# A change to a kernel

A Trainium2 kernel in raw Bass. Each change is traced through the code before it is run; then its result is given, and at the end why.

## The inputs

From the reference program:

~~~python
D_MODEL = 1024
BATCH = 1
SEQ = 256
DEPTH = 1
N_MIXERS = 4
CHUNK = 64
CONV_K = 5
PLE_DIM = 256
GDN_QK_HEADS = 8
GDN_V_HEADS = 16
GDN_HEAD_DIM = 128
GDN_KEY_WIDTH = GDN_QK_HEADS * GDN_HEAD_DIM
GDN_VAL_WIDTH = GDN_V_HEADS * GDN_HEAD_DIM
GDN_CONV_CH = 2 * GDN_KEY_WIDTH + GDN_VAL_WIDTH
GDN_IN = GDN_CONV_CH + GDN_VAL_WIDTH + 4 * GDN_V_HEADS
M2_D_INNER = 2 * D_MODEL
M2_HEAD_DIM = 64
M2_HEADS = M2_D_INNER // M2_HEAD_DIM
M2_GROUPS = 4
M2_HEADS_PER_GROUP = M2_HEADS // M2_GROUPS
M2_STATE = 128
M2_CONV_CH = M2_D_INNER + 2 * M2_GROUPS * M2_STATE
M2_IN = M2_D_INNER + M2_CONV_CH + 2 * M2_HEADS
HG_EXPAND = 128
HG_HEADS = D_MODEL // HG_EXPAND
HG_WIDTH = HG_HEADS * HG_EXPAND
HG_IN = 5 * HG_WIDTH
GLA_HEADS = 4
GLA_KEY_WIDTH = D_MODEL // 2
GLA_VAL_WIDTH = D_MODEL
GLA_K = GLA_KEY_WIDTH // GLA_HEADS
GLA_V = GLA_VAL_WIDTH // GLA_HEADS
GLA_GATE_RANK = 16
GLA_GATE_TEMP = 16.0
GLA_IN = 2 * GLA_KEY_WIDTH + 2 * GLA_VAL_WIDTH + 2 * GLA_GATE_RANK
def setup_inputs(seed=0):
    out = dict(first_inputs(seed))
    for name, value in second_inputs(seed + 1).items():
        if name != "x":
            out[name + "_2"] = value
    return out
def setup_inputs(seed=0):
    import zlib
    import numpy as np
    out = dict(_drawn_inputs(seed))
    spreads = {}
    factors = {'gdn_norm_w': 2.805,
     'moe_b_group': 8.0,
     'moe_b_router': 4.663,
     'e_norm_2': 2.729,
     'e_g_head_2': 4.725,
     'e_s_pool_2': 5.519,
     'o_norm_2': 3.845,
     'o_g_kv_2': 8.0,
     'o_g_q_2': 8.0,
     'o_g_k_2': 8.0}
    for name, (base, spread) in spreads.items():
        noise = np.random.default_rng([zlib.crc32(name.encode()), seed]).standard_normal(out[name].shape)
        drawn = base * np.exp(spread * noise) if base else spread * noise
        out[name] = jnp.asarray(drawn.astype(out[name].dtype))
    for name, factor in factors.items():
        out[name] = (out[name] * factor).astype(out[name].dtype)
    return out
~~~

## The kernel

This version passes the check below. Parts that the changes do not touch are left out, as marked.

~~~python
import numpy as np
import concourse.bass as bass
from concourse import mybir
F32 = mybir.dt.float32
ALU = mybir.AluOpType
ACT = mybir.ActivationFunctionType
AX, AXY = mybir.AxisListType.X, mybir.AxisListType.XY
P = 128
T = 256
NT = T // P
D = 1024
KT = D // P
UC = 256
QKH, VH, HD = 8, 16, 128
REP = VH // QKH
TAPS = 5
# ... lines 17 to 20 left out
CH, CD = 16, 64
IH, IDIM = 4, 64
CAP = 32
# ... lines 24 to 26 left out
OUT_BANKS = (0, 1, 3, 4)
RING = (6, 7, 8, 9, 10, 11, 12, 13, 14, 15, 16, 17, 5, 0, 1, 2, 3, 4)
SEL = 64
# ... lines 30 to 36 stand in the diff
U_GDN = 0
U_GOUT = U_GDN + 3 * QKH
U_MOE = U_GOUT + 8
# ... lines 40 to 53 left out
    def up(self):
        self.n += self.step
        return self.sem, self.step
# ... lines 57 to 77 left out
def constants():
# ... lines 79 to 86 left out
    def level(b):
        def before(u, v):
            return (u // (2 * b) == v // (2 * b)) & ((u // b) % 2 == 0) & ((v // b) % 2 == 1)
        return np.stack([ordered(before, w) for w in (0, 0, 1, 1)], 1)
# ... lines 91 to 99 left out
    far = near + (np.log(np.maximum(dist, 1).astype(np.float32) / np.float32(near))
                  / np.float32(np.log(MAXDIST / near)) * np.float32(BUCKETS - near)).astype(np.int32)
    bucket = np.where(dist < near, dist, np.minimum(far, BUCKETS - 1))
    onehot = np.zeros((P, 2 * T))
    onehot[bucket, np.arange(2 * T)] = 1
    common = {
        "ident": eye, "ones": np.ones((P, P)), "upto_all": i <= j,
        "columns": np.tile(np.array([1e-6, 1e-5, 0.5 * -np.log(HD), 1.0, -1.0, 0, 0, 0]), (P, 1)),
        "places": np.tile(np.arange(1, CAP + 1), (P, 1)),
        "rank4": np.tile(np.arange(4, 0, -1), (P, NT)), "rank8": np.tile(np.arange(8, 0, -1), (P, NT)),
    }
    delta = {
# ... lines 112 to 118 stand in the diff
    return {"common": flat(common), "delta": flat(delta), "late": flat(late), "pool": flat({"window": window})}
def const_map(group):
    at, out = 0, {}
    for k, v in constants()[group].items():
        out[k] = (at, v.shape[1])
        at += v.shape[1]
    return out, at
class Build:
    def __init__(self, nc, ins, out):
# ... lines 128 to 132 left out
        self.ps = nc.alloc_psum_tensor("ps", [P, 8, 512], F32)
# ... lines 134 to 136 left out
        self.bias_rows = nc.dram_tensor("bias_rows", (CH, 2 * T), F32, kind="Internal").ap()
# ... lines 138 to 160 left out
    def bank(self, b, n=512, at=0):
        return self.ps[:, b, at:at + n]
# ... lines 163 to 168 left out
    def slot(self, s):
        if s < 6:
            return self.slots[:, s]
        if s < NSLOT - 2:
            at = ARENA - (NSLOT - 2 - s) * KT * UC
# ... lines 174 to 176 left out
    def flat(self, s):
        return self.slot(s).rearrange("p a b -> p (a b)")
# ... lines 179 to 183 left out
    def project(self, lhs, units, halves, emptied=None, slots=(0, 1, 2, 3)):
        M, groups, done = self.nc.tensor, 4 // halves, []
# ... lines 186 to 201 left out
        M = self.nc.tensor
# ... lines 203 to 211 left out
    def turn_scalar(self, dst, ktiles, banks, turned, kept, scale=None):
        A, n = self.nc.scalar, len(banks)
# ... lines 214 to 222 left out
    def gdn(self):
        al, g, new = self.alloc, Place(), self.signals.of
        H2, M8 = P // 2, [P, 2, 4, P // 2]
# ... lines 226 to 232 left out
        g.eg = al("eg", [P, 2, 2, 2, VH])
        g.xp = al("xp", [P, KT, T])
        g.raw = al("raw", [P, 4, T + TAPS - 1])
# ... lines 236 to 242 stand in the diff
        g.vtm = [al(f"vtm{b}", [P, 2, REP, P]) for b in range(2)]
        g.zr, g.os = (al(n, [P, 2, REP, P]) for n in ("zr", "os"))
        g.o, g.zs = ([al(f"{n}{b}", [P, 2, REP, P]) for b in range(2)] for n in ("o", "zs"))
        g.S, g.U2 = al("S", [P, 2, REP, P]), al("U2", [P, 2, REP, P])
        g.R, g.U = al("R", [P, REP, P]), al("U", [P, REP, P])
# ... lines 248 to 267 stand in the diff
            new("DVE", n) for n in ("raw_cleared", "gate_s1", "gate_abs", "gate_g", "gates_done", "qk_taps", "v_taps", "qk_convolved", "v_convolved",
                                    "squared", "unit_keys", "decay_barred", "a_made", "w_step", "w_made",
                                    "attn_made", "x_made", "state_kept", "rows_left", "queries_out", "out_summed",
# ... lines 271 to 277 stand in the diff
        self.gdn_vector(g)
        self.gdn_gpsimd(g)
    def gdn_sync(self, g):
# ... lines 281 to 284 left out
        for dst, name in ((g.alog, "gdn_a_log"), (g.dtb, "gdn_dt_bias")):
            SP.dma_start(dst[:, :], I[name].rearrange("a d h -> a (d h)").to_broadcast([P, 32])).then_inc(
# ... lines 287 to 306 left out
        self.fill(3, U_GOUT + 5)
        self.fill(4, U_GOUT + 7)
    def chunks(self, a, cc):
# ... lines 310 to 317 stand in the diff
        def project_half(h, j, part):
            s, n = j // 2, j % 2
            if part == 0:
# ... lines 321 to 325 left out
                if j < 2 and h > 1:
                    M.wait_ge(*g.z_kept(2 * (h - 2) + n + 1))
                if j in (2, 3):
                    M.wait_ge(*(g.qk_kept(2 * (h + 1) + n + 1) if h + 1 < QKH else g.z_kept(2 * (h - 1) + n + 1)))
# ... lines 330 to 338 left out
            if part == 1:
                q.then_inc(*(self.multiplied[s] if n == 1 else (g.q_done, g.v0_done, g.z0_done)[s]).up())
        def decay_rows(h):
            M.wait_ge(*g.spread(h + 1))
            if h > 0:
                M.wait_ge(*(g.norm_ln(1) if h == 1 else g.v_kept(h - 1)))
# ... lines 345 to 377 stand in the diff
            for z in (1, 0):
                for x in range(2):
                    q = M.matmul(ps[hx[x], 6, (1 - z) * 256:(2 - z) * 256], g.cv[h % 3][:, z, chunk(x, cc)],
                                 g.S[:, w ^ x, :, :].rearrange("p v e -> p (v e)"), start=True, stop=True,
                                 skip_group_check=True)
            q.then_inc(*g.reads.up())
        def solve(h, n):
# ... lines 385 to 390 stand in the diff
            else:
                M.wait_ge(*g.r_made(3 * h + n))
                M.wait_ge(*g.o_made(4 * h + n))
            for v in range(REP):
                for x in range(2):
                    rhs = g.vtm[h % 2][hx[x], cc, v, :] if n == 0 else g.R[hx[x], v, :]
                    q = M.matmul(ps[hx[x], 7, v * P:(v + 1) * P], g.W[h % 3][hx[x], cc, 2 * w + v], rhs, start=True,
                                 stop=True, skip_group_check=True)
            q.then_inc(*g.us.up())
        def attend(h, n):
            cc, w = g.step[n]
            M.wait_ge(*g.u_kept(4 * h + n + 1))
            M.wait_ge(*g.u2_kept(3 * h + min(n + 1, 3)))
# ... lines 404 to 408 left out
        def add_state(h, n):
# ... lines 410 to 414 left out
            M.wait_ge(*g.k_kept(h + 1))
            M.matmul(bank(6), g.ktm[h % 2][:, cc, :], g.U2[:, :, :, :].rearrange("p x v e -> p (x v e)"), start=True,
                     stop=True).then_inc(*g.adds.up())
        def unit_sums(h):
# ... lines 419 to 422 left out
        def turn_v(h):
            M.wait_ge(*g.v_silu(h + 1))
            M.wait_ge(*(self.y_made(2 * (h - 2) + 2) if h > 1 else g.norm_ln(h + 2)))
# ... lines 426 to 428 left out
            q.then_inc(*g.v_turned.up())
        def keys(h):
            cv = g.cv[h % 3]
            M.wait_ge(*g.unit(h + 1))
            if h > 0:
                M.wait_ge(*g.y_kept(5 * h))
            for cc in range(2):
                M.transpose(bank(3, P, cc * P), cv[:, 1, tile(cc)], ident)
            for cc in range(2):
                for x in range(2):
                    kq = cv[:, :, chunk(x, cc)][:, ::-1]
                    q = M.matmul(ps[hx[x], 3, 256 + cc * P:256 + (cc + 1) * P], cv[:, 1, chunk(x, cc)], kq, start=True,
                                 stop=True, skip_group_check=True)
            q.then_inc(*g.keys.up())
        def turn_out(h):
            M.wait_ge(*g.o_scaled(h + 1))
            if h + 3 < QKH:
                M.wait_ge(*g.norm_ln(h + 4))
            else:
                M.wait_ge(*(g.v_kept(h + 2) if h + 2 <= QKH else self.y_made(2 * (QKH - 1))))
            for cc in range(2):
# ... lines 450 to 464 stand in the diff
                q = M.matmul(bank(2, 64, cc * 64), g.xp[:, k, tile(cc)], g.wab[:, k, :],
                             start=(k == 0), stop=(k == KT - 1), skip_group_check=True)
        q.then_inc(*g.gates.up())
# ... lines 468 to 473 left out
        for w in range(2):
            for x in range(2):
                for cc in range(2):
                    M.matmul(ps[hx[x], 3, (cc * 2 + w) * VH:(cc * 2 + w + 1) * VH], upto[hx[x], w ^ x],
                             g.g[hx[x], cc, w ^ x, :], start=True, stop=True, skip_group_check=True)
                    M.matmul(ps[hx[x], 4, (cc * 2 + w) * VH:(cc * 2 + w + 1) * VH], behind[hx[x], w ^ x],
                             g.g[hx[x], cc, w ^ x, :], start=True, stop=True, skip_group_check=True)
        for x in range(2):
            q = M.matmul(bank(5 + x, 64), c["ones"][hx[x], :], g.g[hx[x], :, :, :].rearrange("p a d h -> p (a d h)"),
                         start=True, stop=True, skip_group_check=True)
        q.then_inc(*g.sums.up())
        decay_rows(0)
        for j in range(2):
            for part in range(2):
# ... lines 488 to 495 stand in the diff
                level_y(h, 1)
            if step:
                solve(h - 1, 0)
            if ahead:
                decay_rows(h + 1)
            if level:
# ... lines 502 to 567 left out
            if level:
                level_z(h, 5)
            if ahead:
                keys(h + 1)
# ... lines 572 to 577 left out
            if last:
                self.out_part(2, 3)
            if step:
# ... lines 581 to 588 stand in the diff
                project_half(h + 2, 1, 1)
            if last:
                for part in range(4):
# ... lines 592 to 605 left out
    def out_part(self, cg, part):
        M, s, t = self.nc.tensor, OUT_SLOTS[0][cg], part // 2
        if part == 0:
            M.wait_ge(*self.arrived[s](self.multiplied[s].n + 1))
        if part % 2 == 0 and cg % 2 == 0:
            M.wait_ge(*self.out_free[2 * t + cg // 2])
# ... lines 612 to 617 left out
        M, s = self.nc.tensor, OUT_SLOTS[1][cg]
# ... lines 619 to 627 left out
    def gdn_scalar(self, g):
        A, bank, two, col, ps, hx = self.nc.scalar, self.bank, self.two, self.col, self.ps, g.halves
        def decay(h, cc):
# ... lines 631 to 633 left out
            for m in range(4 * cc, 4 * cc + 4):
                d = g.dm[:, m // 4, m % 4]
                q = A.activation(d, d, ACT.Exp, bias=g.bias[:, m // 4, m % 4 // 2, 2 * h + m % 2:2 * h + m % 2 + 1])
            q.then_inc(*g.decays.up())
        def keep_qk(h, j):
            A.wait_ge(*(g.q_done(h + 1) if j == 0 else self.multiplied[0](h + 1)))
            if h > 0:
                A.wait_ge(*g.qk_conv(2 * (h - 1) + j + 1))
            A.activation(g.raw[:, j, 2:2 + T], bank(j, T), ACT.Copy).then_inc(*g.qk_kept.up())
        def keep_vr(h, j):
            A.wait_ge(*(g.v0_done(h + 1) if j == 0 else self.multiplied[1](h + 1)))
            if h > 0:
                A.wait_ge(*g.v_conv(2 * (h - 1) + j + 1))
            A.activation(g.raw[:, 2 + j, 2:2 + T], bank(j, T), ACT.Copy).then_inc(*g.vr_kept.up())
        def keep_y(h, l):
# ... lines 649 to 655 stand in the diff
            A.activation(g.U[:, :, :], two(7, 256), ACT.Copy).then_inc(*g.u_kept.up())
            if n < 3:
                if h == 0 and n == 0:
                    A.wait_ge(*g.cleared2(1))
                for x in range(2):
                    for v in range(REP):
                        q = A.activation(g.U2[hx[x], x, v, :], ps[hx[x], 7, v * P:(v + 1) * P], ACT.Copy,
                                         scale=g.ss[hx[x], cc, w, 2 * h + v:2 * h + v + 1])
                q.then_inc(*g.u2_kept.up())
# ... lines 665 to 667 left out
        def silu_v(h):
            A.wait_ge(*g.v_conv(2 * h + 2))
            if h > 0:
                A.wait_ge(*g.v_turned(h))
# ... lines 672 to 675 left out
        def silu_z(h):
            A.wait_ge(*g.z_kept(2 * h + 2))
# ... lines 678 to 680 left out
        def unit(h):
            n = h - 3
            A.wait_ge(*g.unit_sums(h + 1))
# ... lines 684 to 686 left out
            A.activation(g.rn[:, :, :], two(2), ACT.Ln, bias=col(0)).then_inc(*g.norm_ln.up())
            if n >= 0:
                out_ln(n)
            A.wait_ge(*g.norm_ln(h + 1))
            A.activation(g.rn[:, 0], g.rn[:, 0], ACT.Exp, scale=-0.5, bias=col(2))
            A.activation(g.rn[:, 1], g.rn[:, 1], ACT.Exp, scale=-0.5).then_inc(*g.norms.up())
            if n >= 0:
                out_exp(n)
        def keep_z(h, cc):
            A.wait_ge(*(g.z0_done(h + 1) if cc == 0 else self.multiplied[2](h + 1)))
            if h > 0:
                A.wait_ge(*g.z_silu(h))
            A.activation(g.zr[:, cc], two(cc, UC), ACT.Copy).then_inc(*g.z_kept.up())
        def keep_v(h):
            A.wait_ge(*g.v_turned(h + 1))
            A.activation(g.vtm[h % 2][:, :, :, :].rearrange("p c v e -> p (c v e)"), bank(2), ACT.Copy).then_inc(
                *g.v_kept.up())
        def keep_k(h):
            A.wait_ge(*g.attn_made(h + 1))
            A.activation(g.ktm[h % 2][:, :, :], two(3, 2 * P), ACT.Copy).then_inc(*g.k_kept.up())
        def out_squares(h):
# ... lines 708 to 710 left out
            for cc in range(2):
                for v in range(REP):
                    n = 2 * cc + v
                    if n > 0 or h > 0:
                        A.wait_ge(*g.out_squares(4 * h + n))
                    A.activation(g.junk[:, :], g.o[h % 2][:, cc, v, :], ACT.Square, accum_out=g.ost[:, n:n + 1]).then_inc(
                        *g.out_squares.up())
        def out_ln(h):
            A.wait_ge(*g.out_squares(4 * h + 4))
            A.activation(g.ost[:, :], g.ost[:, :], ACT.Ln, scale=1.0 / HD, bias=col(0)).then_inc(*g.out_ln.up())
        def out_exp(h):
            A.wait_ge(*g.out_ln(h + 1))
            A.activation(g.ost[:, :], g.ost[:, :], ACT.Exp, scale=-0.5).then_inc(*g.out_norms.up())
        def keep_out(h):
            A.wait_ge(*g.o_turned(h + 1))
            src = bank(2).rearrange("p (c v x i) -> p c v x i", c=2, v=REP, x=2)
            y = self.yt[:, 2 * h:2 * h + 2, :]
# ... lines 728 to 736 stand in the diff
        A.activation(g.s2[:, :, :], g.s2[:, :, :], ACT.Exp, scale=-1.0).then_inc(*g.gate_exps.up())
        A.wait_ge(*g.gate_exps(1))
        A.activation(g.s2[:, :, :], g.s2[:, :, :], ACT.Ln, bias=1.0).then_inc(*g.gate_ln.up())
# ... lines 740 to 742 left out
        A.wait_ge(*g.sums(1))
        pair = lambda a: a.rearrange("p c w h -> p (c w h)")
        A.activation(pair(g.cum), bank(3, 64), ACT.Copy).then_inc(*g.gate_kept.up())
# ... lines 746 to 750 left out
        silu(0)
        unit(0)
        decay(0, 0)
# ... lines 754 to 760 stand in the diff
            if level:
                keep_y(h, 1)
            if step:
                keep_u(h - 1, 0)
            if h > 1:
                out_squares(h - 2)
            if level:
                keep_vr(h, 0)
                keep_y(h, 2)
            if ahead:
# ... lines 771 to 780 left out
            else:
                out_ln(h - 2)
                out_exp(h - 2)
            if level:
# ... lines 785 to 788 left out
            if ahead:
                decay(h + 1, 1)
            if level:
# ... lines 792 to 797 stand in the diff
                keep_qk(h + 2, 0)
# ... lines 799 to 805 stand in the diff
            if h + 2 < QKH:
                keep_qk(h + 2, 1)
        out_squares(QKH - 1)
        out_ln(QKH - 1)
        out_exp(QKH - 1)
        keep_out(QKH - 1)
    def gdn_vector(self, g):
        V, bank, ps, hx, c = self.nc.vector, self.bank, self.ps, g.halves, self.c
        flat = lambda a: a.rearrange("p a b i -> p (a b i)")
        by_cc = lambda a: a.rearrange("p a b i -> p a (b i)")
        eights = lambda a: a.rearrange("p a b i -> p (a b) i")
        wide = lambda n: self.c[n].unsqueeze(1).to_broadcast([P, 2, 256])
        def bars(h):
            V.wait_ge(*g.rows(h + 1))
            if h > 0:
                V.wait_ge(*g.attn_made(h))
            V.tensor_tensor(by_cc(g.dm), bank(2).rearrange("p (a n) -> p a n", a=2), wide("bars"),
                            ALU.subtract).then_inc(*g.barred.up())
        def conv(h, pair, tap):
# ... lines 825 to 829 left out
            for s in (2 * pair, 2 * pair + 1):
                src, w = g.raw[:, s, tap:tap + T], g.cw[:, h, s * TAPS + tap:s * TAPS + tap + 1]
                if tap == 0:
                    V.tensor_scalar(g.cn[:, s], src, w, None, ALU.mult).then_inc(*g.taps[pair].up())
# ... lines 834 to 837 left out
        def squares(h):
            V.wait_ge(*g.qk_silu(h + 1))
            if h > 0:
                V.wait_ge(*g.unit_sums(h))
            V.tensor_tensor(g.sq[:, :, :], g.cn[:, 0:2], g.cn[:, 0:2], ALU.mult).then_inc(*g.squared.up())
        def apply_unit(h):
            V.wait_ge(*g.norms(h + 1))
# ... lines 845 to 850 left out
        def key_product(h, z):
            kq = bank(3, 256, 256).rearrange("p (a z i) -> p a z i", a=2, z=2)
            return kq[:, :, z].unsqueeze(2).to_broadcast([P, 2, 4, 64])
        def triangles(h):
# ... lines 855 to 886 stand in the diff
            for v in range(REP):
                q = V.scalar_tensor_tensor(g.R[:, v, :], ps[:, 6, v * P:(v + 1) * P],
                                           g.neg[:, cc, w, 2 * h + v:2 * h + v + 1], g.vtm[h % 2][:, cc, v, :],
# ... lines 890 to 919 left out
        def out(h, n):
            cc, w = g.step[n]
            V.wait_ge(*g.avs(4 * h + n + 1))
            o, src = g.o[h % 2][:, cc].rearrange("p v e -> p (v e)"), bank(7, 256, 256)
            if n == 0:
                if h > 1:
                    V.wait_ge(*g.o_scaled(h - 1))
                V.tensor_copy(o, src).then_inc(*g.o_made.up())
            else:
                V.wait_ge(*g.oq_made(3 * h + n))
                V.tensor_tensor(o, o, src, ALU.add).then_inc(*g.o_made.up())
        def out_scale(h):
            V.wait_ge(*g.out_norms(h + 1))
            V.wait_ge(*g.z_silu(h + 1))
            if h > 0:
                V.wait_ge(*g.o_turned(h))
# ... lines 936 to 941 left out
        V.wait_ge(*g.gates(1))
# ... lines 943 to 951 left out
        V.scalar_tensor_tensor(g.s1[:, :, 32:64], g.s1[:, :, 32:64], 0.0, g.s2[:, :, 32:64], ALU.min,
                               ALU.subtract).then_inc(*g.gate_s1.up())
        V.wait_ge(*g.gate_s1(2))
        V.scalar_tensor_tensor(g.g[:, :, :, :].rearrange("p c d h -> p c (d h)"), g.s1[:, :, 0:32], -1.0,
                               g.alog[:, :].unsqueeze(1).to_broadcast([P, 2, 32]), ALU.mult, ALU.mult).then_inc(
# ... lines 957 to 959 left out
        V.tensor_copy(g.lb[hx[1]], lb[hx[1]][:, :, ::-1]).then_inc(*g.gate_g.up())
        V.wait_ge(*g.sums(1))
# ... lines 962 to 965 left out
        V.tensor_tensor(pair(g.bias), pair(g.lb), pair(g.cum), ALU.subtract)
# ... lines 967 to 971 left out
        bars(0)
        squares(0)
# ... lines 974 to 979 stand in the diff
                conv(h + 1, 0, 0)
                conv(h + 1, 0, 1)
                bars(h + 1)
            if level:
                update(h, 1)
            if ahead:
# ... lines 986 to 989 left out
            if ahead:
# ... lines 991 to 1008 left out
            if ahead:
# ... lines 1010 to 1012 left out
            if level:
                conv(h, 1, 2)
                update(h, 4)
# ... lines 1016 to 1018 left out
                out(h - 1, 2)
            if level:
# ... lines 1021 to 1034 stand in the diff
        by_cc = lambda a: a.rearrange("p a b i -> p a (b i)")
        def spread(h):
            if h > 0:
                G.wait_ge(*g.rows(h))
            eye = self.c["eye2"].unsqueeze(1).unsqueeze(1).to_broadcast([P, 4, 2, 64])
            G.tensor_tensor(g.D[:, :, :, :].rearrange("p a (w v) i -> p (a w) v i", w=2), eye,
                            g.cum[:, :, :, 2 * h:2 * h + 2].rearrange("p a w v -> p (a w) v").unsqueeze(3).to_broadcast(
# ... lines 1042 to 1061 stand in the diff
    def moe(self):
        al, g, new = self.alloc, Place(), self.signals.of
        self.top = 0
        NG, FT = GROUPS + EXPERTS, HID // P
        g.rows = al("rows", [P, 2, D])
# ... lines 1067 to 1123 left out
    def moe_sync(self, g):
# ... lines 1125 to 1127 left out
        SP.dma_start(g.br[:, :], I["b_route"].to_broadcast([P, GROUPS + EXPERTS])).then_inc(*g.loaded.up())
        for at, name in ((0, "ln_g"), (1, "ln_b")):
            SP.dma_start(g.rows[:, at], I[name][0, 0:1].to_broadcast([P, D])).then_inc(*g.loaded.up())
# ... lines 1131 to 1136 left out
        for at, name in ((0, "ln_g"), (1, "ln_b")):
            SP.dma_start(g.rows[:, at], I[name][0, 1:2].to_broadcast([P, D])).then_inc(*g.loaded.up())
# ... lines 1139 to 1143 left out
        M, bank, c = self.nc.tensor, self.bank, self.c
# ... lines 1145 to 1235 left out
    def moe_scalar(self, g):
        A = self.nc.scalar
# ... lines 1238 to 1245 left out
        A.activation(g.xg[:, 0:4], g.half(0), ACT.Copy).then_inc(*g.xg_a.up())
        for i in range(STEPS):
# ... lines 1248 to 1252 left out
            A.activation(g.swt[:, :, :], self.bank(3, T).rearrange("p (t s) -> p t s", t=NT), ACT.Copy).then_inc(
                *g.swt_kept.up())
            if i + 1 < STEPS:
                A.wait_ge(*g.gathered_a(i + 2))
                A.activation(g.xg[:, 0:4], g.half(0), ACT.Copy).then_inc(*g.xg_a.up())
            A.wait_ge(*g.h_turned(i + 1))
            A.activation(g.ht[:, :, :], self.bank(3, 2 * P, 2 * P).rearrange("p (f s) -> p f s", f=2),
                         ACT.Copy).then_inc(*g.ht_kept.up())
# ... lines 1261 to 1263 left out
            A.activation(g.og[:, 0:512], self.bank(0), ACT.Copy).then_inc(*g.og_a.up())
        A.activation(self.warm[:, 1:2], self.col(3), ACT.Ln)
    def norm_scalar(self, g, stats, ready, n):
        A, var = self.nc.scalar, stats[:, :, 13:14]
        A.wait_ge(*ready)
        A.activation(var, var, ACT.Ln, bias=self.col(1)).then_inc(*g.var_ln.up())
        A.wait_ge(*g.var_ln(n + 1))
        A.activation(var, var, ACT.Exp, scale=-0.5).then_inc(*g.var_exp.up())
    def norm_vector(self, g, row, var):
        V, st = self.nc.vector, g.stats
# ... lines 1274 to 1293 left out
    def moe_vector(self, g):
        V, c, bank, m = self.nc.vector, self.c, self.bank, g.m
# ... lines 1296 to 1322 left out
        V.tensor_tensor(e1[:, :, 0:GROUPS], gl, m[:, :, 0].unsqueeze(2).to_broadcast([P, NT, GROUPS]),
                        ALU.subtract).then_inc(*g.shifted.up())
# ... lines 1325 to 1339 left out
        V.tensor_tensor(m[:, :, 4], m[:, :, 3], m[:, :, 2], ALU.subtract).then_inc(*g.top_gap.up())
# ... lines 1341 to 1404 left out
        M, FT, bank = self.nc.tensor, HID // P, self.bank
# ... lines 1406 to 1427 left out
    def spill_scalar(self, g):
        A, FT = self.nc.scalar, HID // P
        for i in range(EXPERTS):
# ... lines 1431 to 1437 left out
            A.activation(g.hdt[:, :, :], self.bank(2).rearrange("p (f t) -> p f t", f=FT), ACT.Copy).then_inc(
                *g.spill_kept.up())
    def spill_vector(self, g):
        V = self.nc.vector
# ... lines 1442 to 1452 left out
        V = self.nc.vector
# ... lines 1454 to 1462 left out
    def embed(self):
        al, g, new = self.alloc, Place(), self.signals.of
# ... lines 1465 to 1468 left out
        g.xt_kept, g.gates = (new("ACT", n) for n in ("xt_kept", "gates_made"))
        g.gated, self.embedded = (new("DVE", n) for n in ("embedding_gated", "embedding_added"))
        SP, A, V = self.nc.sync, self.nc.scalar, self.nc.vector
# ... lines 1472 to 1482 left out
        M = self.nc.tensor
# ... lines 1484 to 1499 left out
        A = self.nc.scalar
# ... lines 1501 to 1506 left out
    def embed_vector(self, g):
        V = self.nc.vector
        for cg in range(4):
            V.wait_ge(*g.embedded)
            V.wait_ge(*g.gates(cg + 1))
# ... lines 1512 to 1516 left out
    def even(self):
        al, g, new = self.alloc, Place(), self.signals.of
# ... lines 1519 to 1556 left out
    def even_sync(self, g):
# ... lines 1558 to 1566 left out
        SP.dma_start(g.bif[:, :], I["e_b_if_2"].to_broadcast([P, 2 * AH])).then_inc(*g.loaded.up())
# ... lines 1568 to 1576 left out
    def norm_rows_scalar(self, g, src, sq, width, eps):
        A, st = self.nc.scalar, g.st
# ... lines 1579 to 1582 left out
        A.activation(st[:, 0:NT], st[:, 0:NT], ACT.Ln, scale=1.0 / width, bias=self.col(eps)).then_inc(*g.st_ln.up())
        A.wait_ge(*g.st_ln.last())
        A.activation(st[:, 0:NT], st[:, 0:NT], ACT.Exp, scale=-0.5).then_inc(*g.st_exp.up())
    def even_tensor(self, g):
        M, c, bank = self.nc.tensor, self.c, self.bank
# ... lines 1588 to 1595 left out
        q.then_inc(*g.gates.up())
# ... lines 1597 to 1614 left out
        q.then_inc(*g.sums.up())
# ... lines 1616 to 1636 left out
        M.wait_ge(*g.w_made(2))
# ... lines 1638 to 1678 left out
        M, done = self.nc.tensor, []
# ... lines 1680 to 1690 left out
    def even_scalar(self, g):
        A, bank = self.nc.scalar, self.bank
# ... lines 1693 to 1698 left out
        A.activation(g.l2[:, :, :], g.l2[:, :, :], ACT.Exp, scale=-1.0).then_inc(*g.abs_exp.up())
# ... lines 1700 to 1702 left out
        for i in range(2):
            for s in range(4):
# ... lines 1705 to 1707 left out
                A.activation(g.raw[:, 2 * s:2 * s + 2, 3:3 + T], bank(s).rearrange("p (n t) -> p n t", n=2),
                             ACT.Copy).then_inc(*g.raw_kept.up())
# ... lines 1710 to 1712 left out
        for cg in range(4):
            A.wait_ge(*g.projected[cg])
            A.activation(g.pj[:, 0, :, cg * UC:(cg + 1) * UC], bank(cg).rearrange("p (t n) -> p t n", t=NT),
                         ACT.Copy).then_inc(*g.kept.up())
        A.wait_ge(*g.a_rows(1))
        for b in range(2):
            A.activation(g.arow[:, 2 * b:2 * b + 2], bank(6 + b).rearrange("p (h s) -> p h s", h=2),
                         ACT.Copy).then_inc(*g.rows_kept.up())
# ... lines 1721 to 1726 left out
        for n in range(4, 20):
# ... lines 1728 to 1731 left out
            A.activation(dst, bank(i % 4).rearrange("p (t n) -> p t n", t=NT),
                         ACT.Silu if i < 8 else ACT.Copy).then_inc(*g.kept.up())
        for b in range(3):
            A.wait_ge(*g.w_turned(b + 1))
            A.activation(g.wt[:, :, b], bank(b).rearrange("p (h j) -> p h j", h=AH), ACT.Copy).then_inc(
# ... lines 1737 to 1739 left out
        for i in range(4):
            b = i % 2
            A.wait_ge(*(g.pool_done if i == 3 else g.pooled(i + 1)))
            A.activation(g.pT[:, 2 * b:2 * b + 2], bank(b).rearrange("p (f t) -> p f t", f=2), ACT.Copy).then_inc(
# ... lines 1744 to 1759 left out
    def even_vector(self, g):
        V, c, bank = self.nc.vector, self.c, self.bank
# ... lines 1762 to 1778 left out
        for i in range(2):
# ... lines 1780 to 1782 left out
            for s in range(4):
                V.wait_ge(*g.raw_kept(4 * i + s + 1))
                for tap in range(4):
                    for n in range(2):
                        j = 2 * s + n
                        o, src = g.qk[:, 8 * i + j, :], g.raw[:, j, tap:tap + T]
# ... lines 1789 to 1801 left out
        for t in range(NT):
# ... lines 1803 to 1811 left out
            for h in range(AH):
                src = bank(4 + h // 2, T, (h % 2) * T) if t == 1 else bank(6, P, h * P)
# ... lines 1814 to 1845 left out
    def odd(self):
        al, g, new = self.alloc, Place(), self.signals.of
# ... lines 1848 to 1879 left out
        (g.xn_made, g.step, g.masked, g.squares, g.scaled, g.biased, g.maxed, g.out_made, g.added) = (
            new("DVE", n) for n in ("xn_made", "vector_step", "mask_made", "squares_made", "qk_scaled",
                                    "logits_biased", "maxima_made", "out_made", "odd_added"))
# ... lines 1883 to 1892 left out
    def odd_sync(self, g):
# ... lines 1894 to 1902 left out
        for t in range(NT):
            src = bass.AP(self.bias_rows.tensor, P, [[1, P], [2 * T, CH], [1, (t + 1) * P]])
# ... lines 1905 to 1911 left out
        M, c, bank = self.nc.tensor, self.c, self.bank
# ... lines 1913 to 2016 left out
    def odd_scalar(self, g):
        A, bank = self.nc.scalar, self.bank
# ... lines 2019 to 2028 left out
        A.activation(g.wi[:, :, :], bank(6, NT * IH, T).rearrange("p (t n) -> p t n", t=NT), ACT.Copy,
                     scale=IH ** -0.5).then_inc(*g.index_kept.up())
        A.wait_ge(*g.c_done)
        A.activation(g.ck[:, :, :], self.two(4), ACT.Copy).then_inc(*g.c_kept.up())
        for t in range(NT):
# ... lines 2034 to 2037 left out
            for h in range(IH):
                q = A.activation(g.rl[:, h, 0:S], bank(g.pairs[t][h % 2], S, (h // 2) * S), ACT.Relu,
                                 scale=IDIM ** -0.5)
# ... lines 2041 to 2097 left out
        V, c, bank = self.nc.vector, self.c, self.bank
# ... lines 2099 to 2127 left out
        for n, src in ((0, g.pq[:, 0]), (1, g.kk)):
# ... lines 2129 to 2134 left out
        for n, src in ((0, g.pq[:, 0]), (1, g.kk)):
# ... lines 2136 to 2170 left out
    def odd_gpsimd(self, g):
        G = self.nc.gpsimd
# ... lines 2173 to 2183 left out
def layout(I):
    A = {}
# ... lines 2186 to 2193 left out
        heads.append(np.stack([pack_units(q)[0, 0] for q in parts]))
    cols = lambda w: pack_units(w)[0]
    halves = lambda w: pack_units(w).transpose(1, 0, 2, 3, 4).reshape(-1, P, KT, UC)
# ... lines 2197 to 2239 left out
    A = layout(I)
    for k in KEEP:
        A[k] = I[k]
# ... lines 2243 to 2252 left out
    A = arrays_of(inputs)
# ... lines 2254 to 2258 left out
~~~

## The check

Each version is built for the chip and then run in the instruction-level simulator with its race detector on. The run must end, and the outputs must be finite and agree with the reference within bounds. A version can fail by a data race, a semaphore race, a deadlock, NaN or inf, wrong values, a read of memory that it has not written, or a refusal by the build. The simulator fills memory that was never written with NaN and refuses most reads of bytes that still belong to an earlier tile.

## Change 1, to the kernel above

~~~diff
--- before.py
+++ after.py
@@ -30,7 +30,7 @@
 BUCKETS, MAXDIST = 32, 128
 ALPHA = 2.0 ** 0.25
 BIG = 1e30
-LEVELS = (1, 2, 4, 8, 16, 32)
+LEVELS = (1, 2, 4, 8, 16)
 NSLOT = 18
 TAKEN = -2.0 ** 126
 ARENA = 27500
@@ -112,7 +112,8 @@
         "eye2": ci == cj, "together": same,
         "upto": np.stack([ci <= cj, ci >= cj], 1), "behind": np.stack([ci > cj, ci < cj], 1),
         "bars": np.stack([~ordered(lambda u, v: u <= v, w) for w in (0, 0, 1, 1)], 1) * BIG,
-        "levels": np.stack([level(b) for b in LEVELS], 1),
+        "eye32": (r % 32)[:, None] == np.arange(32)[None, :],
+        "levels": np.stack([level(b) for b in LEVELS], 1).reshape(P, len(LEVELS), 4, 2, 32)[r, :, :, r // 32 % 2],
     }
     late = {"late": late * BIG, "onehot": onehot}
     flat = lambda g: {k: np.ascontiguousarray(v.reshape(P, -1).astype(np.float32)) for k, v in g.items()}
@@ -236,7 +237,8 @@
         g.cn, g.vv = al("cn", [P, 4, T]), al("vv", [P, 2, T])
         g.cv = [al(f"cv{n}", [P, 2, T]) for n in range(3)]
         g.sq, g.rn = al("sq", [P, 2, T]), al("rn", [P, 2, T])
-        g.D, g.dm, g.at, g.mt, g.X, g.Y = (al(n, M8) for n in ("D", "dm", "at", "mt", "X", "Y"))
+        g.D, g.dm, g.at = (al(n, M8) for n in ("D", "dm", "at"))
+        g.ac, g.mt, g.X, g.Y, g.Wc = (al(n, [P, 2, 4, 32]) for n in ("ac", "mt", "X", "Y", "Wc"))
         g.att = [al(f"att{b}", M8) for b in range(2)]
         g.W = [al(f"W{b}", M8) for b in range(3)]
         g.ktm = [al(f"ktm{b}", [P, 2, P]) for b in range(2)]
@@ -248,20 +250,21 @@
         g.ost, g.junk = al("ost", [P, 4]), al("junk", [P, P])
         g.lvt = self.c["levels"].rearrange("p (l n) -> p l n", l=len(LEVELS))
         g.halves = (slice(0, H2), slice(H2, P))
+        g.quarters = [slice(32 * q, 32 * q + 32) for q in range(4)]
         g.step = ((0, 0), (1, 0), (1, 1), (0, 1))
         g.inputs, g.xt_in, g.common, g.constants, self.x_in = (
             new("SP", n, 16) for n in ("gate_inputs_in", "xt_in", "common_in", "delta_constants_in", "x_in"))
-        (g.gates, g.sums, g.rows, g.q_done, g.v0_done, g.z0_done, g.unit_sums, g.v_turned, g.keys, g.o_turned, g.x0,
+        (g.gates, g.sums, g.rows, g.q_done, g.v0_done, g.z0_done, g.unit_sums, g.v_turned, g.keys, g.o_turned,
          g.ys, g.zx, g.zw, g.reads, g.us, g.avs, g.adds) = (
             new("PE", n) for n in ("gates", "gate_sums", "decay_rows", "q_projected", "v0_projected", "z0_projected",
-                                   "unit_sums", "v_turned", "keys", "out_turned", "x_first", "y_product",
+                                   "unit_sums", "v_turned", "keys", "out_turned", "y_product",
                                    "zx_product", "zw_product", "state_read", "u_product", "attn_product",
                                    "state_added"))
         (g.gate_exps, g.gate_ln, g.gate_kept, g.qk_kept, g.vr_kept, g.qk_silu, g.v_silu, g.z_silu, g.norm_ln, g.norms, g.z_kept,
-         g.v_kept, g.k_kept, g.decays, g.x_kept, g.y_kept, g.u_kept, g.u2_kept, g.out_squares, g.out_ln,
+         g.v_kept, g.k_kept, g.decays, g.w_crossed, g.y_kept, g.u_kept, g.u2_kept, g.out_squares, g.out_ln,
          g.out_norms, self.y_made) = (
             new("ACT", n) for n in ("gate_exps", "gate_ln", "gate_kept", "qk_kept", "v_raw_kept", "qk_silu", "v_silu", "z_silu",
-                                    "norm_ln", "norms", "z_kept", "v_kept", "k_kept", "decays", "x_kept", "y_kept",
+                                    "norm_ln", "norms", "z_kept", "v_kept", "k_kept", "decays", "w_crossed", "y_kept",
                                     "u_kept", "u_scaled", "out_squares", "out_ln", "out_norms", "y_made"))
         (g.cleared, g.gate_s1, g.gate_abs, g.gate_g, g.gate_done, g.tap_qk, g.tap_v, g.qk_conv, g.v_conv, g.squared, g.unit, g.barred,
          g.a_made, g.w_step, g.w_made, g.attn_made, g.x_made, g.s_kept, g.r_made, g.oq_made, g.o_made, g.o_scaled) = (
@@ -271,7 +274,8 @@
                                     "out_scaled"))
         self.out_done = new("PE", "out_projected")
         g.taps = (g.tap_qk, g.tap_v)
-        g.cleared2, g.spread, g.masked = (new("POOL", n) for n in ("u2_cleared", "gates_spread", "level_masked"))
+        g.compact = new("ACT", "blocks_compact")
+        g.cleared2, g.spread, g.masked = (new("POOL", n) for n in ("u2_w_cleared", "gates_spread", "level_masked"))
         self.gdn_sync(g)
         self.gdn_tensor(g)
         self.gdn_scalar(g)
@@ -310,8 +314,7 @@
         return a.rearrange("p z (q i) -> p z q i", q=4)[:, :, cc:4 - cc:3 - 2 * cc, :]
     def gdn_tensor(self, g):
         M, c, bank, ps = self.nc.tensor, self.c, self.bank, self.ps
-        ident, hx = c["ident"], g.halves
-        eye2 = c["eye2"]
+        ident, hx, hq = c["ident"], g.halves, g.quarters
         upto, behind = (c[n].rearrange("p (d i) -> p d i", d=2) for n in ("upto", "behind"))
         chunk = lambda x, cc: slice(cc * P + x * 64, cc * P + x * 64 + 64)
         tile = lambda cc: slice(cc * P, (cc + 1) * P)
@@ -345,33 +348,44 @@
             M.matmul(bank(2), c["together"], g.D[:, :, :, :].rearrange("p a b i -> p (a b i)"), start=True,
                      stop=True).then_inc(*g.rows.up())
         def level_y(h, l):
-            M.wait_ge(*g.masked(5 * h + l))
             if l == 1:
-                M.wait_ge(*g.x_kept(h + 1))
+                M.wait_ge(*g.x_made(9 * h + 1))
                 M.wait_ge(*g.k_kept(h + 1))
             else:
-                M.wait_ge(*g.x_made(9 * h + 2 * (l - 2) + 1))
+                M.wait_ge(*g.x_made(9 * h + 2 * l - 2))
+            if l < 5:
+                M.wait_ge(*g.masked(4 * h + l))
             for m in range(8):
-                for x in range(2):
-                    q = M.matmul(ps[hx[x], 3, m * 64:m * 64 + 64], g.mt[hx[x], m // 4, m % 4], g.X[hx[x], m // 4, m % 4],
-                                 start=True, stop=True, skip_group_check=True)
+                cc, w, n = m // 4, m % 4 // 2, slice(m * 32, m * 32 + 32)
+                if l < 5:
+                    for p in hq:
+                        q = M.matmul(ps[p, 3, n], g.mt[p, cc, m % 4], g.X[p, cc, m % 4], start=True, stop=True,
+                                     skip_group_check=True)
+                else:
+                    for x in range(2):
+                        a, b = w ^ x, 1 - (w ^ x)
+                        q = M.matmul(ps[hq[2 * x + b], 3, n], g.at[hq[2 * x + a], cc, m % 4, 32 * b:32 * b + 32],
+                                     g.X[hq[2 * x + a], cc, m % 4], start=True, stop=True, skip_group_check=True)
             q.then_inc(*g.ys.up())
         def level_z(h, l):
-            W = g.W[h % 3]
             M.wait_ge(*g.y_kept(5 * h + l))
             if l > 1:
-                M.wait_ge(*g.x_made(9 * h + 2 * (l - 2) + 2))
-            if l < 5:
-                for m in range(8):
+                M.wait_ge(*g.x_made(9 * h + 2 * l - 1))
+            elif h > 0:
+                M.wait_ge(*g.w_crossed(h))
+            for m in range(8):
+                cc, w, n = m // 4, m % 4 // 2, slice(m * 32, m * 32 + 32)
+                if l < 5:
+                    for p in hq:
+                        q = M.matmul(ps[p, 4, n], g.Wc[p, cc, m % 4], g.Y[p, cc, m % 4], start=True, stop=True,
+                                     skip_group_check=True)
+                else:
                     for x in range(2):
-                        q = M.matmul(ps[hx[x], 4, m * 64:m * 64 + 64], W[hx[x], m // 4, m % 4],
-                                     g.Y[hx[x], m // 4, m % 4], start=True, stop=True, skip_group_check=True)
-                q.then_inc(*g.zx.up())
-            for m in range(8):
-                for x in range(2):
-                    q = M.matmul(ps[hx[x], 5, m * 64:m * 64 + 64], g.Y[hx[x], m // 4, m % 4],
-                                 W[hx[x], m // 4, m % 4], start=True, stop=True, skip_group_check=True)
-            q.then_inc(*g.zw.up())
+                        a, b = w ^ x, 1 - (w ^ x)
+                        q = M.matmul(ps[hq[2 * x + a], 4, n], g.Y[hq[2 * x + b], cc, m % 4],
+                                     g.W[h % 3][hq[2 * x + b], cc, m % 4, 32 * b:32 * b + 32], start=True, stop=True,
+                                     skip_group_check=True)
+            q.then_inc(*(g.zx if l < 5 else g.zw).up())
         def read_state(h, n):
             cc, w = g.step[n]
             M.wait_ge(*g.s_kept(3 * h + n))
@@ -385,6 +399,7 @@
             cc, w = g.step[n]
             if n == 0:
                 M.wait_ge(*g.x_made(9 * h + 9))
+                M.wait_ge(*g.w_crossed(h + 1))
                 M.wait_ge(*g.v_kept(h + 1))
                 if h > 0:
                     M.wait_ge(*g.o_made(4 * h))
@@ -450,15 +465,6 @@
                 for v in range(REP):
                     q = M.transpose(bank(2, P, (cc * 2 + v) * P), g.os[:, cc, v, :], ident)
             q.then_inc(*g.o_turned.up())
-        def first_x(h):
-            M.wait_ge(*g.w_made(h + 1))
-            if h > 0:
-                M.wait_ge(*g.x_made(9 * h - 2))
-            for m in range(8):
-                for x in range(2):
-                    q = M.matmul(ps[hx[x], 4, m * 64:m * 64 + 64], g.W[h % 3][hx[x], m // 4, m % 4], eye2[hx[x], :],
-                                 start=True, stop=True, skip_group_check=True)
-            q.then_inc(*g.x0.up())
         M.wait_ge(*g.inputs(5))
         for cc in range(2):
             for k in range(KT):
@@ -488,8 +494,7 @@
                 project_half(1, j, part)
         unit_sums(0)
         keys(0)
-        first_x(0)
-        self.out_free = [g.z_kept(2 * QKH - 1), g.z_kept(2 * QKH), g.y_kept(5 * QKH), g.x_made(9 * QKH)]
+        self.out_free = [g.z_kept(2 * QKH - 1), g.z_kept(2 * QKH), g.y_kept(5 * QKH), g.w_crossed(QKH)]
         for h in range(QKH + 1):
             level, step, ahead, last = h < QKH, h > 0, h + 1 < QKH, h == QKH
             if level:
@@ -581,8 +586,6 @@
                 attend(h - 1, 3)
             if h + 2 < QKH:
                 project_half(h + 2, 1, 0)
-            if ahead:
-                first_x(h + 1)
             if level:
                 turn_v(h)
             if h + 2 < QKH:
@@ -649,7 +652,28 @@
             A.wait_ge(*g.ys(5 * h + l))
             if l > 1:
                 A.wait_ge(*g.zw(5 * h + l - 1))
-            A.activation(g.Y[:, :, :, :].rearrange("p a b i -> p (a b i)"), bank(3), ACT.Copy).then_inc(*g.y_kept.up())
+            A.activation(g.Y[:, :, :, :].rearrange("p a b i -> p (a b i)"), bank(3, 256), ACT.Copy).then_inc(*g.y_kept.up())
+        def compact(h):
+            A.wait_ge(*g.a_made(h + 1))
+            if h > 0:
+                A.wait_ge(*g.masked(4 * h))
+                A.wait_ge(*g.w_step(h))
+            for n, p in enumerate(g.quarters):
+                r = n % 2
+                q = A.activation(g.ac[p].rearrange("p a b i -> p (a b) i"),
+                                 g.at[p, :, :, 32 * r:32 * r + 32].rearrange("p a b i -> p (a b) i"), ACT.Copy)
+            q.then_inc(*g.compact.up())
+        def cross(h):
+            A.wait_ge(*g.zw(h + 1))
+            if h == 0:
+                A.wait_ge(*g.cleared2(1))
+            for x in range(2):
+                for a in range(2):
+                    p, w = g.quarters[2 * x + a], a ^ x
+                    src = bank(4, 256).rearrange("p (c z i) -> p c z i", c=2, z=4)[p, :, 2 * w:2 * w + 2]
+                    q = A.activation(g.W[h % 3][p, :, 2 * w:2 * w + 2, 32 * (1 - a):32 * (2 - a)], src, ACT.Copy,
+                                     scale=-1.0)
+            q.then_inc(*g.w_crossed.up())
         def keep_u(h, n):
             cc, w = g.step[n]
             A.wait_ge(*g.us(4 * h + n + 1))
@@ -728,9 +752,6 @@
             for cc in range(2):
                 A.activation(self.chunks(y, cc), src[:, cc], ACT.Copy, scale=g.nw[:, 0:1]).then_inc(
                     *self.y_made.up())
-        def keep_x(h):
-            A.wait_ge(*g.x0(h + 1))
-            A.activation(g.X[:, :, :, :].rearrange("p a b i -> p (a b i)"), bank(4), ACT.Copy).then_inc(*g.x_kept.up())
         A.wait_ge(*g.inputs(5))
         A.activation(g.alog[:, :], g.alog[:, :], ACT.Exp)
         A.wait_ge(*g.gate_abs(1))
@@ -754,7 +775,7 @@
         decay(0, 1)
         keep_qk(1, 0)
         keep_qk(1, 1)
-        keep_x(0)
+        compact(0)
         keep_k(0)
         for h in range(QKH + 1):
             level, step, ahead = h < QKH, h > 0, h + 1 < QKH
@@ -792,6 +813,7 @@
                 keep_z(h, 1)
                 keep_y(h, 5)
                 silu_v(h)
+                cross(h)
             if h > 1:
                 keep_out(h - 2)
             if h + 2 < QKH:
@@ -799,7 +821,7 @@
             if step:
                 keep_u(h - 1, 3)
             if ahead:
-                keep_x(h + 1)
+                compact(h + 1)
                 keep_k(h + 1)
             if level:
                 keep_v(h)
@@ -855,32 +877,37 @@
             V.wait_ge(*g.keys(h + 1))
             V.wait_ge(*g.decays(2 * h + 2))
             if h > 0:
-                V.wait_ge(*g.masked(5 * h))
-            W = by_cc(g.W[h % 3])
+                V.wait_ge(*g.ys(5 * h))
             V.tensor_tensor(g.at[:, :, :, :], key_product(h, 0), g.dm[:, :, :, :], ALU.mult).then_inc(*g.a_made.up())
-            V.wait_ge(*g.a_made(h + 1))
-            V.tensor_tensor(W, by_cc(g.at), g.lvt[:, 0].unsqueeze(1).to_broadcast([P, 2, 256]), ALU.mult).then_inc(
-                *g.w_step.up())
+        def inverse_begin(h):
+            V.wait_ge(*g.compact(h + 1))
+            if h > 0:
+                V.wait_ge(*g.x_made(9 * h))
+            V.tensor_tensor(by_cc(g.Wc), by_cc(g.ac), g.lvt[:, 0].unsqueeze(1).to_broadcast([P, 2, 128]),
+                            ALU.mult).then_inc(*g.w_step.up())
             V.wait_ge(*g.w_step(h + 1))
-            V.tensor_tensor(eights(g.W[h % 3]), self.c["eye2"].unsqueeze(1).to_broadcast([P, 8, 64]), eights(g.W[h % 3]),
+            V.tensor_tensor(eights(g.Wc), self.c["eye32"].unsqueeze(1).to_broadcast([P, 8, 32]), eights(g.Wc),
                             ALU.subtract).then_inc(*g.w_made.up())
+            V.wait_ge(*g.w_made(h + 1))
+            V.transpose(flat(g.X), flat(g.Wc)).then_inc(*g.x_made.up())
         def attention(h):
             V.tensor_tensor(g.att[h % 2][:, :, :, :], key_product(h, 1), g.dm[:, :, :, :], ALU.mult).then_inc(
                 *g.attn_made.up())
         def update(h, l):
-            n = 9 * h + 2 * (l - 1)
-            W = g.W[h % 3]
-            if l < 5:
-                V.wait_ge(*g.zx(4 * h + l))
-                if l > 1:
-                    V.wait_ge(*g.x_made(n - 1))
-                V.tensor_tensor(flat(g.X), flat(g.X), bank(4), ALU.subtract).then_inc(*g.x_made.up())
-            V.wait_ge(*g.zw(5 * h + l))
-            if l > 1:
-                V.wait_ge(*g.x_made(n))
+            n = 9 * h + 2 * l - 1
+            V.wait_ge(*g.zx(4 * h + l))
+            V.wait_ge(*g.x_made(n))
+            V.tensor_tensor(flat(g.X), flat(g.X), bank(4, 256), ALU.subtract).then_inc(*g.x_made.up())
+            V.wait_ge(*g.x_made(n + 1))
+            if l < 4:
+                V.transpose(flat(g.Wc), flat(g.X)).then_inc(*g.x_made.up())
             else:
-                V.wait_ge(*g.w_made(h + 1))
-            V.tensor_tensor(flat(W), flat(W), bank(5), ALU.subtract).then_inc(*g.x_made.up())
+                if h == 0:
+                    V.wait_ge(*g.cleared2(1))
+                for q, p in enumerate(g.quarters):
+                    r = q % 2
+                    t = V.transpose(eights(g.W[h % 3])[p, :, 32 * r:32 * r + 32], eights(g.X)[p])
+                t.then_inc(*g.x_made.up())
         def left(h, n):
             cc, w = g.step[n]
             V.wait_ge(*g.reads(3 * h + n))
@@ -974,6 +1001,7 @@
         apply_unit(0)
         triangles(0)
         attention(0)
+        inverse_begin(0)
         for h in range(QKH + 1):
             level, step, ahead = h < QKH, h > 0, h + 1 < QKH
             if ahead:
@@ -1021,14 +1049,13 @@
                 conv(h, 1, 4)
             if step:
                 left(h - 1, 3)
-            if level:
-                update(h, 5)
             if ahead:
                 triangles(h + 1)
+                attention(h + 1)
             if step:
                 out(h - 1, 3)
             if ahead:
-                attention(h + 1)
+                inverse_begin(h + 1)
         out_scale(QKH - 1)
     def gdn_gpsimd(self, g):
         G = self.nc.gpsimd
@@ -1042,20 +1069,22 @@
                                 [P, 4, 2, 64]), ALU.mult).then_inc(*g.spread.up())
         def mask(h, l):
             if l == 1:
-                G.wait_ge(*g.a_made(h + 1))
+                G.wait_ge(*g.compact(h + 1))
                 if h > 0:
-                    G.wait_ge(*g.ys(5 * h))
+                    G.wait_ge(*g.ys(5 * h - 1))
             else:
                 G.wait_ge(*g.ys(5 * h + l - 1))
-            G.tensor_tensor(by_cc(g.mt), by_cc(g.at), g.lvt[:, l].unsqueeze(1).to_broadcast([P, 2, 256]),
+            G.tensor_tensor(by_cc(g.mt), by_cc(g.ac), g.lvt[:, l].unsqueeze(1).to_broadcast([P, 2, 128]),
                             ALU.mult).then_inc(*g.masked.up())
+        for n in range(3):
+            G.memset(g.W[n][:, :, :, :], 0.0)
         G.memset(g.U2[:, :, :, :], 0.0).then_inc(*g.cleared2.up())
         G.wait_ge(*g.constants(1))
         G.wait_ge(*g.gate_kept(1))
         spread(0)
         spread(1)
         for h in range(QKH):
-            for l in range(1, 6):
+            for l in range(1, 5):
                 mask(h, l)
                 if l == 1 and h + 2 < QKH:
                     spread(h + 2)
~~~

### Trace

1. Hunks in order.
- `LEVELS` drops 32, leaving five entries (indices 0 to 4).
- The constants gain `eye32`; `levels` is gathered to 32 columns per partition.
- `D`, `dm`, `at` stay [P,2,4,64]; `ac`, `mt`, `X`, `Y`, `Wc` are [P,2,4,32].
- Signals: `x0` and `x_kept` go; `w_crossed`, `compact` and `quarters` arrive.
- PE: `level_y` and `level_z` are rewritten on bank 3 columns 0:256 and bank 4 columns 0:256; bank 5 leaves the levels; `zx` and `zw` increments change; `solve` gains a wait; `first_x` goes; `out_free[3]` becomes `w_crossed(QKH)`.
- ACT: `keep_y` copies 256 columns; `compact` and `cross` are new; `keep_x` goes.
- DVE: `triangles` is split, `inverse_begin` is new, `update` is rewritten, `update(h, 5)` is removed and `attention(h + 1)` moves earlier.
- GPSIMD: masks run on `ac` for l = 1..4, and `W` is cleared.

2. Constants. `.reshape(P, len(LEVELS), 4, 2, 32)[r, :, :, r // 32 % 2]` takes 64 columns as two 32-column halves and keeps the half on the diagonal: [128,5,4,32], so 128 columns per level. `lvt[:, l]` broadcast to [P,2,128] fits `by_cc` of [P,2,4,32]. The largest index used is 4. The definition of `r` is on left-out lines; the shapes agree if it is the partition number.

3. Space. Six tiles of 512 fp32 become three of 512 and five of 256: 3072 columns fall to 2816. The constants shrink as well, since 6*256 becomes 5*128 plus 32. No growth.

4. `x_made` count. `inverse_begin` adds 1 and `update(h, 1..4)` adds 2 each, so 9 per head. In `update`, `n = 9*h + 2*l - 1`: at h=0, l=1 it waits for 1, makes X as count 2, waits for 2, and makes Wc as count 3. At l=4 it makes X as count 8 and the W blocks as count 9. `level_y` at l=2 waits for 2 and at l=5 for 8; `level_z` at l=2 waits for 3 and at l=5 for 9. `solve` waits for `9*h + 9`. For h=3 the base is 27 and the last value 36. The counts agree.

5. `masked` count. `for l in range(1, 5)` gives four per head. `level_y` waits `masked(4 * h + l)` for l<5, and `compact(h)` waits `masked(4 * h)`, the last mask of head h-1 that read `ac`. For l=1, `mask` waits `ys(5 * h - 1)`, which is level 4 of head h-1, the last reader of `mt`. Closed.

6. `zx` and `zw` counts. The new increment is `q.then_inc(*(g.zx if l < 5 else g.zw).up())`, at the end of `level_z`. So `zx` rises four times per head and `zw` once, where the old code raised `zw` at every level (five per head). Which waits name `zw`? `cross(h)` has `A.wait_ge(*g.zw(h + 1))`, which fits one per head. `update` no longer names it. `keep_y`, however, keeps these context lines:
`if l > 1:`
`A.wait_ge(*g.zw(5 * h + l - 1))`
The hunk edits only the `A.activation` line after them.

7. First trip, h=0. ACT runs `keep_y(0, 1)`: it waits `ys(1)`, has no `zw` wait, and makes `y_kept` 1. PE `level_z(0, 1)` waits `y_kept(1)`, writes bank 4 and raises `zx` to 1; `zw` stays 0. DVE `update(0, 1)` proceeds on `zx(1)` and brings `x_made` to 3. PE `level_y(0, 2)` waits `x_made(2)` and `masked(2)` and can raise `ys` to 2. ACT `keep_y(0, 2)`, called after `keep_vr(h, 0)`, passes `ys(2)` and then waits `zw(1)`.

8. Who can bring `zw` to 1? Only `level_z(0, 5)`, whose first wait is `y_kept(5 * h + l)`, that is `y_kept(5)`. That count needs `keep_y(0, 2)` through `keep_y(0, 5)` on ACT. ACT stands at `keep_y(0, 2)`, and the Trainium skill states that ScalarE's queue is strict FIFO, so no later copy passes it. PE stalls in `level_z(0, 2)` on `y_kept(2)`, DVE in `update(0, 2)` on `zx(2)`, and GPSIMD at `mask(0, 3)` or soon after. The cycle is keep_y(0,2) → zw(1) → level_z(0,5) → y_kept(5) → keep_y(0,2). No printed line outside `level_z` increments `zw`, and `cross` depends on one increment per head. This is a hang on every schedule.

9. Could the count be rescued later? For h=1, l=2 the wait would be `zw(6)`, while at most one increment exists by then. The wait is wrong at every head, so no schedule avoids it.

10. Remaining places: PE tiles. At l=5, w=0, x=0: a=0, b=1, so rows 0–31 write quadrant 1; at w=1, a=1, b=0, so rows 32–63 write quadrant 0. Each bank 3 quadrant therefore has one source row tile within the level, and bank 4 has the mirror. Starts at 0/32/64/96 are among the tile positions that the Trainium skill names for TensorE.

11. W contents. `memset` clears all three `W` buffers; `update(h, 4)` transposes 32×32 blocks into the diagonal, and `cross` writes one off-diagonal block per chunk, always at the same positions. The other off-diagonal blocks stay zero. Both DVE and ACT wait `cleared2(1)`, raised after the clears. The order of GPSIMD's memsets within one core's partitions is by the instruction sequence, and the increment hangs on the later U2 clear. The Trainium skill warns that the cores are not synchronised with each other, yet completion joins all eight, and each core takes its own share in order.

12. Bank 3 and `at`. `triangles(h)` waits `ys(5 * h)`, after level 5 read `at`; `level_y(h, 1)` waits `k_kept`, which follows `attn_made`, so the key product in 256:512 has been read. `X` is overwritten only after `update` waits `zx`, itself behind the `ys` reads through `y_kept`. `inverse_begin` operands are fp32 in SBUF; its VectorE transpose is block-wise 32×32, which suits these tiles. Nothing refused is visible here.

13. Weighing. The rewritten arithmetic is consistent, but the `zw` wait kept in `keep_y` was sized for five increments per head and now gets one, late. Head 0, level 2 should already stop for ever, before any output. Forecast: deadlock, certain on the printed lines.

Verdict before the run: it deadlocks (chance of passing: 2 in 100).

### Result

The version deadlocked.

~~~text
DeadlockException: Deadlock detected!
simulate(): machine quiescent with 10 timeline(s) still parked — deadlock:
  Core 0: PE waits for ACT, ACT waits for PE.
  The program has branches, so an instruction said to be still to come may never run.
  Core 0: PE is stuck at I-330 (EventSemaphore, just before kernel.py:380): y_kept (Sem174) is 1 and must be >= 2. ACT I-4094 (Activation, kernel.py:655) would add 1, but ACT is stuck at it; 41 more instructions would add to it.
  Core 0: ACT is stuck at I-4094 (Activation, kernel.py:655): zw_product (Sem154) is 0 and must be >= 1. PE I-566 (Matmult, kernel.py:385) would add 1, but comes 226 instructions after I-330, where PE is stuck; 16 more instructions would add to it.
  Core 0: SP is stuck at I-72 (DMACopy, kernel.py:184): slot1_multiplied (Sem101) is 0 and must be >= 1. PE I-366 (Matmult, kernel.py:337) would add 1, but comes 36 instructions after I-330, where PE is stuck; 26 more instructions would add to it.
  Core 0: PL is stuck at I-6051 (TensorTensor, kernel.py:1077): y_product (Sem152) is 2 and must be >= 3. PE I-400 (Matmult, kernel.py:362) would add 1, but comes 69 instructions after I-330, where PE is
~~~

## Trying a fix

Steps 6 to 8 found it: zw_product 0, needed 1, is keep_y(0, 2)'s wait; y_kept 1, needed 2, parks level_z(0, 2). The wait must count zx. Separately, attention, moved before out(h - 1, 3), lost its avs cover against attend(h - 1, 3), which likely reads that att buffer.

~~~diff
--- before.py
+++ after.py
@@ -652,5 +652,5 @@
             A.wait_ge(*g.ys(5 * h + l))
             if l > 1:
-                A.wait_ge(*g.zw(5 * h + l - 1))
+                A.wait_ge(*g.zx(4 * h + l - 1))
             A.activation(g.Y[:, :, :, :].rearrange("p a b i -> p (a b i)"), bank(3, 256), ACT.Copy).then_inc(*g.y_kept.up())
         def compact(h):
@@ -892,4 +892,6 @@
             V.transpose(flat(g.X), flat(g.Wc)).then_inc(*g.x_made.up())
         def attention(h):
+            if h > 1:
+                V.wait_ge(*g.avs(4 * (h - 1)))
             V.tensor_tensor(g.att[h % 2][:, :, :, :], key_product(h, 1), g.dm[:, :, :, :], ALU.mult).then_inc(
                 *g.attn_made.up())
~~~

Level l - 1 raises zx to 4h + l - 1 after its last read of Y, so levels 2 to 5 are covered; level 1 follows cross, which waited zw(h). The avs wait asks for the count that out(h - 1, 3) takes next on VectorE, so it should add no cycle. The risk is a hidden race or a numerical slip in the 32-wide blocks, including left-out lines. Passing is likelier than not. Chance of passing: 82 in 100.

The patched version passed the check.

The pass confirms that the `zx` wait closes the deadlock at its source, with the new level scheme kept; the patched version was not run on a chip. The `avs` wait rests partly on the left-out lines of `attend`, and no run tested it alone. It gives up the chance that the move opened for `attention(h + 1)` to write ahead of `attend(h - 1, 3)`. The printed code shows no other wait on `zw` to mend.

## Why change 1 failed

The rule is counting, from the code: a wait for a count needs enough increments to reach it, none of which depends on the wait. Before the change `level_z` raised `zw` at every level, so `5 * h + l - 1` named the preceding level, the last reader of `Y`. A chip would hang too (not run): ScalarE takes its queue in order, as step 8 has it, and PE matmuls stay in program order.

The trace in hindsight. The forecast of a deadlock was right, and steps 6 to 8 decided it.

Step 12 is false in "`X` is overwritten only after `update` waits `zx`": `inverse_begin` also writes `X`, by `V.transpose(flat(g.X), flat(g.Wc))`. For later heads that write is ordered after PE's reads of `X` by `ys(5 * h)` in the preceding `triangles`, and after VectorE's own transposes of `X` in `update(h - 1, 4)` by `inverse_begin`'s wait for `x_made(9 * h)`.

Step 1 is false where it lists `quarters` among the signals: `g.quarters` is a list of four partition slices. Step 11 is false in "one off-diagonal block per chunk": `cross` writes one such block for each direction `w` and each `v` of a chunk, four in all.

The result settles step 8's GPSIMD position: it is `mask(0, 4)`.

Step 2 rested on the left-out definition of `r`, and the patched version's pass bears its reading out. Step 1 noted the move of `attention(h + 1)`, but no later step tested its write of `g.att` against the likely reads by `attend(h - 1, 3)`. The patched version orders the two by `avs`; the move without that wait was not run past the deadlock.

To carry over. When a change moves, adds or removes a semaphore's increments, recompute every remaining wait on that semaphore, including waits in unchanged context lines, for every trip and level, beginning with the first at which the wait applies.
